# A change to a kernel

A Trainium2 kernel in Tile for eight cores. Each change is traced through the code before it is run; then its result is given, and at the end why.

## The inputs

From the reference program:

~~~python
D_MODEL = 1024
BATCH = 1
SEQ = 2048
DEPTH = 1
D_MIX = D_MODEL
D_MLSTM = D_MIX // 2
D_POOL = D_MIX - D_MLSTM
N_MLSTM_HEADS = 4
HEAD_DIM = D_MLSTM // N_MLSTM_HEADS
POOL_WINDOWS = (2, 4, 8, 16)
N_POOL_GROUPS = len(POOL_WINDOWS)
POOL_GROUP_DIM = D_POOL // N_POOL_GROUPS
N_DIRS = 2
N_GATE_COLS = N_DIRS * 2 * N_MLSTM_HEADS
D_IN_PROJ = 4 * D_MLSTM + N_GATE_COLS + D_POOL
D_FF = 4 * D_MODEL
CHUNK = 128
EPS = 1e-6
kernel_name = "hybrid_mlstm_pool_adaln_encoder"
_drawn_inputs = setup_float32
def setup_float32(seed: int = 0) -> dict:
    key = jax.random.key(0)
    ks = jax.random.split(key, 17)
    f32 = jnp.float32
    H = N_MLSTM_HEADS
    def nrm(k, shape, scale):
        return jax.random.normal(k, shape, f32) * scale
    x = nrm(ks[0], (BATCH, SEQ, D_MODEL), 1.0)
    c = nrm(ks[1], (BATCH, D_MODEL), 1.0)
    w_ada = nrm(ks[2], (DEPTH, D_MODEL, 6 * D_MODEL), D_MODEL ** -0.5)
    b_ada = nrm(ks[3], (DEPTH, 6 * D_MODEL), 0.02)
    g_mix = 1.0 + nrm(ks[4], (DEPTH, D_MODEL), 0.05)
    w_in = nrm(ks[5], (DEPTH, D_MODEL, D_IN_PROJ), D_MODEL ** -0.5)
    b_igate = nrm(ks[6], (DEPTH, N_DIRS, H), 0.1)
    b_fgate = (jnp.broadcast_to(jnp.linspace(3.0, 6.0, H, dtype=f32), (DEPTH, N_DIRS, H))
               + nrm(ks[7], (DEPTH, N_DIRS, H), 0.1))
    g_head = 1.0 + nrm(ks[8], (DEPTH, D_MLSTM), 0.05)
    w_pool = nrm(ks[9], (DEPTH, N_POOL_GROUPS, POOL_GROUP_DIM, POOL_GROUP_DIM), POOL_GROUP_DIM ** -0.5)
    pool_scale = 1.0 + nrm(ks[10], (DEPTH, D_POOL), 0.1)
    w_out = nrm(ks[11], (DEPTH, D_MIX, D_MODEL), D_MIX ** -0.5)
    g_ffn = 1.0 + nrm(ks[12], (DEPTH, D_MODEL), 0.05)
    w_ff1 = nrm(ks[13], (DEPTH, D_MODEL, D_FF), D_MODEL ** -0.5)
    w_ff2 = nrm(ks[14], (DEPTH, D_FF, D_MODEL), D_FF ** -0.5)
    g_final = 1.0 + nrm(ks[15], (D_MODEL,), 0.05)
    return {"x": x, "c": c, "w_ada": w_ada, "b_ada": b_ada, "g_mix": g_mix, "w_in": w_in,
            "b_igate": b_igate, "b_fgate": b_fgate, "g_head": g_head, "w_pool": w_pool,
            "pool_scale": pool_scale, "w_out": w_out, "g_ffn": g_ffn, "w_ff1": w_ff1,
            "w_ff2": w_ff2, "g_final": g_final}
def setup_float32(seed=0):
    import zlib
    import numpy as np
    out = dict(_drawn_inputs(seed))
    spreads = {}
    factors = {'b_igate': 8.0, 'g_head': 5.602}
    for name, (base, spread) in spreads.items():
        noise = np.random.default_rng([zlib.crc32(name.encode()), seed]).standard_normal(out[name].shape)
        drawn = base * np.exp(spread * noise) if base else spread * noise
        out[name] = __import__('jax').numpy.asarray(drawn.astype(out[name].dtype))
    for name, factor in factors.items():
        out[name] = (out[name] * factor).astype(out[name].dtype)
    return out
def setup_inputs():
    return {k: jnp.asarray(v).astype(jnp.bfloat16) for k, v in setup_float32(0).items()}
~~~

## The kernel

This version passes the check below. Parts that the changes do not touch are left out, as marked.

~~~python
import ml_dtypes
import numpy as np
from concourse import mybir
import concourse.bass as bass
from concourse.masks import make_identity
from concourse.libnrt import (
    TRN2_NUM_CORES_PER_NODE as NODE,
    PhysicalAddress,
    get_dma_mask_from_physical,
    logical_to_physical_core_id,
)
from concourse.kernels.custom_comms.operand import DstId, remote_transfer
BF = mybir.dt.bfloat16
F32 = mybir.dt.float32
AF = mybir.ActivationFunctionType
ALU = mybir.AluOpType
AX = mybir.AxisListType
ET = mybir.EngineType
G8 = [list(range(8))]
EPS = 1e-6
T = 256
WINS = (2, 4, 8, 16)
C_EDGE, C_LEFT, C_RIGHT, C_SEL, C_END = 10, 74, 82, 90, 346
def input_shard_spec():
    ax = ("core_a", "core_b", "hbm")
    return {
        "x": (None, ax, None),
        "c": (None, ax),
        "w_ada": (None, ax, None),
    }
# ... lines 31 to 48 left out
def _const_table():
    t = np.zeros((128, 1408), np.float32)
    i = np.arange(128)
    t[:, 0:128] = np.eye(128)
    t[:, 128:256] = np.where(i[:, None] <= i[None, :], 0.0, 1e30)
    t[:, 256:384] = np.where(i[:, None] >= i[None, :], 0.0, 1e30)
    s = t[:, 384:].reshape(128, 8, 128)
    for h in range(4):
        s[h, 2 * h, :] = 1.0
        s[32 + h, 2 * h + 1, :] = 1.0
    return t.astype(ml_dtypes.bfloat16)
def kernel(tc, ins, outs):
    nc = tc.nc
    V, S, G, PE, SP = nc.vector, nc.scalar, nc.gpsimd, nc.tensor, nc.sync
# ... lines 63 to 70 left out
    ):
        hcm = tc.sbuf_pool(name="phase1", bufs=1)
        hp = hcm.__enter__()
        def bank(dt=F32):
            return pp.tile([128, 512 if dt == F32 else 1024], dt, name="bank", tag="bank")
        c_col = hp.tile([128, 1], BF, name="c_col")
        SP.dma_start(out=c_col[:], in_=ins["c"].rearrange("o k -> k o"))
        wada1 = hp.tile([128, 2048], BF, name="wada1", tag="w4k")
        SP.dma_start(out=wada1[:], in_=ins["w_ada"][0, :, 0:2048])
        xt = hp.tile([128, 2, 1024], BF, name="xt")
        for t in range(2):
            S.dma_start(out=xt[:, t, :], in_=ins["x"][0, t * 128:(t + 1) * 128, :])
        cst = cp.tile([128, 1408], BF, name="cst")
        SP.dma_start(out=cst[:, 0:128], in_=ctable[:, 0:128])
        idb, mk, sel = cst[:, 0:128], cst[:, 128:384], cst[:, 384:1408].rearrange("p (h c) -> p h c", h=8)
        w_in = ins["w_in"][0].rearrange("(k p) n -> p k n", p=128)
        rows = hp.tile([76, 128], BF, name="rows")
# ... lines 88 to 92 left out
        wg0 = hp.tile([128, 8, 16], BF, name="wg0")
        SP.dma_start(out=wg0[:], in_=w_in[:, :, 2048:2064])
        gb = hp.tile([64, 2], BF, name="gb")
        V.memset(gb[:], 0.0)
        wg = hp.tile([128, 8, 2, 64], BF, name="wg")
# ... lines 98 to 102 left out
        ctab = hp.tile([128, C_END], F32, name="ctab")
        G.dma_start(out=ctab[:], in_=table[bass.ds(pid * 128, 128), :])
        ghr = hp.tile([128, 512], BF, name="ghr")
        onesb = cp.tile([128, 128], BF, name="onesb")
        V.memset(onesb[:], 1.0)
        warm = hp.tile([128, 512], BF, name="warm")
        V.memset(warm[:], 1.0)
        ones64 = hp.tile([64, 128], F32, name="ones64")
        V.memset(ones64[:], 1.0)
        epsc = cp.tile([128, 2], F32, name="epsc")
        V.memset(epsc[:, 0:1], EPS)
        V.memset(epsc[:, 1:2], 4.0 * EPS)
        me = hp.tile([64, 10], F32, name="me")
        V.memset(me[:], 0.0)
        v2 = hp.tile([128, 2, 4, 2, 65], BF, name="v2")
        G.memset(v2[:], 1.0)
        Mb = hp.tile([128, T], BF, name="Mb")
        V.memset(Mb[64:128, :], 0.0)
        dum = hp.tile([128, 4], F32, name="dum")
        def warmup(n):
            ps = bank()
            for i in range(n):
                PE.matmul(ps[:], lhsT=onesb[:], rhs=warm[:], start=True, stop=True)
        def gate(dst, after):
            V.tensor_copy(dst, after)
        warmup(8)
        th = hp.tile([128, 1], F32, name="th")
        S.activation(th[:], c_col[:], AF.Tanh, scale=0.5)
        cact = hp.tile([128, 1], BF, name="cact")
        V.scalar_tensor_tensor(out=cact[:], in0=th[:], scalar=1.0, in1=c_col[:], op0=ALU.add, op1=ALU.mult)
        id32 = hp.tile([128, 128], F32, name="id32")
        junk = hp.tile([128, 1024], BF, name="junk", tag="tagJ")
        rs = hp.tile([128, 4], F32, name="rs")
        ri = hp.tile([128, 2], F32, name="ri")
        S.activation(junk[:], xt[:, 0, :], AF.Square, accum_out=rs[:, 0:1])
        S.activation(dum[:, 0:1], th[:], AF.Sqrt, scale=0.0, bias=1.0)
        pm = bank()
        for j in range(16):
            PE.matmul(pm[:, j:j + 1], lhsT=wada1[:, j * 128:(j + 1) * 128], rhs=cact[:], start=True, stop=True)
        m1 = hp.tile([128, 16], F32, name="m1")
        V.tensor_scalar(out=m1[:], in0=pm[:, 0:16], scalar1=0.5, scalar2=None, op0=ALU.mult)
        g1 = hp.tile([128, 8, 16], F32, name="g1")
        with tc.collective(replica_groups=G8, shared_outs=[g1[:]], sems=1, stream="m1") as cc:
# ... lines 146 to 148 left out
        def load_win(nm, c0, after):
            w = wp.tile([128, 8, 512], BF, name=nm, tag=nm)
            gate(w[0:1, 0, 0:1], after)
            SP.dma_start(out=w[:], in_=w_in[:, :, c0:c0 + 512])
            win[nm] = w
        load_win("wv", 1024, m1[0:1, 0:1])
# ... lines 155 to 157 left out
        xT = cp.tile([128, 8, T], BF, name="xT")
        ptr = bank(BF)
        PE.transpose(ptr[:, 0:76], rows[:], idb[0:76, 0:76])
        junk2 = kp.tile([128, 1024], BF, name="junk2", tag="xn")
        S.activation(junk[:, 512:1024], xt[:, 1, 512:1024], AF.Square, accum_out=rs[:, 2:3])
        V.scalar_tensor_tensor(out=junk2[:, 0:512], in0=xt[:, 1, 0:512], scalar=1.0, in1=xt[:, 1, 0:512], op0=ALU.mult,
                               op1=ALU.mult, accum_out=rs[:, 1:2])
        S.activation(rs[:, 0:1], rs[:, 0:1], AF.Sqrt, scale=1.0 / 1024, bias=epsc[:, 0:1])
        V.tensor_tensor(out=rs[:, 1:2], in0=rs[:, 1:2], in1=rs[:, 2:3], op=ALU.add)
        S.activation(rs[:, 1:2], rs[:, 1:2], AF.Sqrt, scale=1.0 / 1024, bias=epsc[:, 0:1])
        S.activation(dum[:, 1:2], rs[:, 1:2], AF.Softplus, scale=0.0)
        xns = []
        for t in range(2):
            V.reciprocal(ri[:, t:t + 1], rs[:, t:t + 1])
            xn = kp.tile([128, 1024], BF, name="xn", tag="xn")
            V.tensor_scalar(out=xn[:], in0=xt[:, t, :], scalar1=ri[:, t:t + 1], scalar2=None, op0=ALU.mult)
            xns.append(xn)
        colv = cp.tile([128, 76], F32, name="colv")
        V.tensor_copy(colv[:], ptr[:, 0:76])
        pxs = []
        for t in range(2):
            pt = bank(BF)
            for k in range(8):
                PE.transpose(pt[:, k * 128:(k + 1) * 128], xt[:, t, k * 128:(k + 1) * 128], idb)
            pxs.append(pt)
        pts = [bank(BF), bank(BF)]
        for t in range(2):
            for k in range(8):
                PE.transpose(pts[k // 4][:, (k % 4) * 256 + t * 128:(k % 4) * 256 + (t + 1) * 128],
                             xns[t][:, k * 128:(k + 1) * 128], idb)
        md1 = hp.tile([128, 16], F32, name="md1")
        V.tensor_reduce(out=md1[:], in_=g1[:].rearrange("p r f -> p f r"), axis=AX.X, op=ALU.add)
        V.tensor_tensor(out=md1[:], in0=md1[:], in1=colv[:, 0:16], op=ALU.add)
        A1 = hp.tile([128, 8], F32, name="A1")
        V.scalar_tensor_tensor(out=A1[:], in0=md1[:, 8:16], scalar=1.0, in1=colv[:, 48:56], op0=ALU.add, op1=ALU.mult)
        hT = hp.tile([128, 8, T], BF, name="hT")
        for k in (0, 4, 1, 5, 2, 6, 3, 7):
            src = pts[k // 4][:, (k % 4) * 256:(k % 4) * 256 + 256]
            if k >= 4:
                S.activation(hT[:, k, :], src, AF.Identity, scale=A1[:, k:k + 1], bias=md1[:, k:k + 1])
            else:
                V.tensor_scalar(out=hT[:, k, :], in0=src, scalar1=A1[:, k:k + 1], scalar2=md1[:, k:k + 1],
                                op0=ALU.mult, op1=ALU.add)
        for ty in range(2):
            for d in range(2):
                G.tensor_copy(wg[:, :, 1 - ty, 32 * d:32 * d + 4], wg0[:, :, d * 8 + ty * 4:d * 8 + ty * 4 + 4])
        gb32 = hp.tile([64, 2], F32, name="gb32")
        G.tensor_copy(gb32[:, 0:1], gb[:, 0:1])
        G.tensor_scalar(out=gb32[:, 1:2], in0=gb[:, 1:2], scalar1=-1.0, scalar2=None, op0=ALU.mult)
        pg = bank()
        for i, k in enumerate((0, 4, 1, 5, 2, 6, 3, 7)):
            PE.matmul(pg[:, 0:256], lhsT=wg[:, k, :, :].rearrange("p a c -> p (a c)"), rhs=hT[:, k, :],
                      start=(i == 0), stop=(i == 7))
# ... lines 211 to 217 left out
        lf = hp.tile([64, T], F32, name="lf", tag="lf")
        S.activation(lf[:], pg[0:64, 0:256], AF.Softplus, scale=-1.0, bias=gb32[:, 1:2])
        S.activation(dum[0:64, 2:3], lf[:, 0:1], AF.Exp, scale=0.0)
        for t in range(2):
            S.activation(xT[:, :, t * 128:(t + 1) * 128], pxs[t][:].rearrange("p (k t) -> p k t", k=8), AF.Copy)
        B = hp.tile([64, T], F32, name="B")
        a = hp.tile([64, T], F32, name="a")
        Ml = hp.tile([64, T], F32, name="Ml")
        ab = hp.tile([64, 3], F32, name="ab")
        one = ones64[:, 0:1]
        V.tensor_copy(id32[:], idb)
        V.tensor_tensor_scan(out=B[0:32, :], data0=one[0:32, :].to_broadcast([32, T]), data1=lf[0:32, :], initial=0.0, op0=ALU.mult, op1=ALU.subtract)
        V.tensor_tensor_scan(out=B[32:64, ::-1], data0=one[32:64, :].to_broadcast([32, T]), data1=lf[32:64, ::-1], initial=0.0, op0=ALU.mult, op1=ALU.subtract)
        V.scalar_tensor_tensor(out=a[:], in0=pg[64:128, 0:256], scalar=gb32[:, 0:1], in1=B[:], op0=ALU.add, op1=ALU.subtract)
        V.tensor_tensor_scan(out=Ml[0:32, :], data0=a[0:32, :], data1=a[0:32, :], initial=-1e30, op0=ALU.max, op1=ALU.max)
        V.tensor_tensor_scan(out=Ml[32:64, ::-1], data0=a[32:64, ::-1], data1=a[32:64, ::-1], initial=-1e30, op0=ALU.max, op1=ALU.max)
# ... lines 234 to 237 left out
        nA = hp.tile([64, 1], F32, name="nA")
        V.tensor_scalar(out=nA[:], in0=ab[:, 0:1], scalar1=-1.0, scalar2=None, op0=ALU.mult)
        gab = hp.tile([64, 8, 2], F32, name="gab")
        with tc.collective(replica_groups=G8, shared_outs=[gab[:]], sems=1, stream="ab") as cc:
# ... lines 242 to 245 left out
        tcol = hp.tile([128, 3, 2, 64], F32, name="tcol")
        def to_cols(i, src):
            pt = bank()
            for t in range(2):
                PE.transpose(pt[:, t * 64:(t + 1) * 64], src[:, t * 128:(t + 1) * 128], id32[0:64, 0:64])
            V.tensor_copy(tcol[:, i, :, :], pt[:, 0:128].rearrange("p (t r) -> p t r", t=2))
        def v_evac(t):
            S.activation(v2[:, t, :, :, 0:64], pvs[t][:].rearrange("p (h a e) -> p h a e", h=4, a=2), AF.Copy)
        kT = hp.tile([128, 4, T], BF, name="kT")
        qT = hp.tile([128, 4, T], BF, name="qT")
        def feat_mm(w, pair, mid=None):
            ps = bank()
            for hh in range(2):
                h = pair * 2 + hh
                for k in range(8):
                    PE.matmul(ps[:, hh * 256:(hh + 1) * 256], lhsT=w[:, k, h * 128:(h + 1) * 128],
                              rhs=hT[:, k, :], start=(k == 0), stop=(k == 7))
                if hh == 0 and mid:
                    mid()
            return ps
        def feat_evac(dst, ps, pair, scale):
            S.activation(dst[:, 2 * pair:2 * pair + 2, :], ps[:].rearrange("p (a t) -> p a t", a=2), AF.Copy, scale=scale)
        ktm = hp.tile([128, 2, 4, 128], BF, name="ktm", tag="tagJ")
        vw = hp.tile([128, 2, 8, 130], BF, name="vw", tag="tagB")
        msg1 = hp.tile([128, 8, 130], BF, name="msg1", tag="msg")
        def ktm_tr(pair):
            pt = bank(BF)
            for t in range(2):
                for hh in range(2):
                    PE.transpose(pt[:, (t * 2 + hh) * 128:(t * 2 + hh + 1) * 128],
                                 kT[:, 2 * pair + hh, t * 128:(t + 1) * 128], idb)
            V.tensor_copy(ktm[:, :, 2 * pair:2 * pair + 2, :], pt[:, 0:512].rearrange("p (t h d) -> p t h d", t=2, h=2))
        def vw_mul(E, t, h, d):
            args = dict(out=vw[:, t, 2 * h + d, :], scalar=tcol[:, 0, t, 32 * d + h:32 * d + h + 1])
            src = v2[:, t, h, :, :].rearrange("p a e -> p (a e)")
            if E is S:
                S.activation(args["out"], src, AF.Copy, scale=args["scalar"])
            else:
                V.tensor_scalar(out=args["out"], in0=src, scalar1=args["scalar"], scalar2=None, op0=ALU.mult)
        def states(h):
            pst = bank()
            for d in range(2):
                for t in range(2):
                    PE.matmul(pst[:, d * 130:(d + 1) * 130], lhsT=ktm[:, t, h, :], rhs=vw[:, t, 2 * h + d, :],
                              start=(t == 0), stop=(t == 1))
            V.tensor_copy(msg1[:, 2 * h:2 * h + 2, :].rearrange("p a (d e) -> p d a e", d=2),
                          pst[:, 0:260].rearrange("p (d a e) -> p d a e", d=2, a=2))
        v_evac(0)
        wk = hp.tile([64, T], F32, name="wk", tag="lf")
        S.activation(wk[:], a[:], AF.Exp, bias=nA[:])
        v_evac(1)
        def cols01():
            to_cols(0, wk)
            to_cols(1, a)
        def vws(h, E):
            for t in range(2):
                for d in range(2):
                    vw_mul(E, t, h, d)
# ... lines 304 to 310 left out
        feat_evac(kT, pk1, 1, 1.0)
        V.tensor_tensor_scan(out=me[0:32, 1:9], data0=gab[0:32, :, 0], data1=gab[0:32, :, 1], initial=0.0, op0=ALU.max, op1=ALU.add)
        V.tensor_tensor_scan(out=me[32:64, 8:0:-1], data0=gab[32:64, ::-1, 0], data1=gab[32:64, ::-1, 1], initial=0.0, op0=ALU.max, op1=ALU.add)
        mej = hp.tile([64, 10], F32, name="mej")
        mi = hp.tile([64, 1], F32, name="mi")
        V.scalar_tensor_tensor(out=mej[:], in0=me[:], scalar=1.0, in1=ctab[0:64, 0:10], op0=ALU.mult, op1=ALU.mult,
                               accum_out=mi[:])
        V.tensor_scalar(out=Mb[0:64, :], in0=Ml[:], scalar1=mi[:], scalar2=None, op0=ALU.max)
        dg = hp.tile([64, 64], F32, name="dg")
        V.tensor_scalar(out=dg[:], in0=id32[0:64, 0:64], scalar1=mi[:], scalar2=None, op0=ALU.mult)
        cf = hp.tile([64, 2, 8], F32, name="cf")
        mx = hp.tile([64, 8], F32, name="mx")
# ... lines 323 to 326 left out
        V.tensor_tensor(out=cf[:, 1, :], in0=gab[:, :, 0], in1=mx[:], op=ALU.subtract)
        S.activation(cf[:], cf[:], AF.Exp)
        fl = hp.tile([64, T], F32, name="fl", tag="fl")
        V.tensor_tensor(out=fl[:], in0=B[:], in1=Mb[0:64, :], op=ALU.add)
        S.activation(fl[:], fl[:], AF.Exp, scale=-1.0)
        ktm_tr(0)
        def mid_q0():
            states(0)
            states(1)
            ktm_tr(1)
# ... lines 337 to 340 left out
        r1 = hp.tile([128, 8, 130], BF, name="r1")
# ... lines 342 to 344 left out
        pbc = bank()
        PE.matmul(pbc[:, 0:64], lhsT=ones64[:], rhs=dg[:], start=True, stop=True)
        mdc = hp.tile([128, 64], F32, name="mdc")
        V.tensor_copy(mdc[:], pbc[:, 0:64])
        pcf = bank()
        for d in range(2):
            PE.matmul(pcf[:, d * 16:(d + 1) * 16], lhsT=ctab[0:64, C_SEL + d * 128:C_SEL + (d + 1) * 128],
                      rhs=cf[:].rearrange("p a r -> p (a r)"), start=True, stop=True)
        cfb = hp.tile([128, 2, 2, 8], F32, name="cfb")
        V.tensor_copy(cfb[:].rearrange("p d a r -> p (d a r)"), pcf[:, 0:32])
        U = hp.tile([128, 4, 272], F32, name="U", tag="tagA")
        def u_proj(g):
            ps = bank()
            for k in range(8):
                PE.matmul(ps[:, 0:256], lhsT=win["wu"][:, k, g * 128:(g + 1) * 128], rhs=hT[:, k, :],
                          start=(k == 0), stop=(k == 7))
            S.activation(U[:, g, 8:264], ps[:, 0:256], AF.Copy)
        ws = hp.tile([128, 8, 384], BF, name="ws")
        qp = hp.tile([128, 8, T], BF, name="qp")
        def score_mm(h):
            pS = bank()
            for s in range(2):
                PE.matmul(pS[:, s * 256:(s + 1) * 256], lhsT=kT[:, h, s * 128:(s + 1) * 128], rhs=qT[:, h, :],
                          start=True, stop=True)
            pMs = []
            for d in range(2):
# ... lines 371 to 375 left out
                pMv = pM[:].rearrange("p (a t c) -> p a t c", a=2, t=2)
                PE.matmul(pMv[:, 0], lhsT=sel[:, hd, :], rhs=mrow, start=True, stop=True)
                PE.matmul(pMv[:, 1], lhsT=sel[:, hd, :], rhs=mrow, start=True, stop=False)
                PE.matmul(pMv[:, 1], lhsT=idb, rhs=mk[:, d * 128:(d + 1) * 128].unsqueeze(1).to_broadcast([128, 2, 128]),
                          start=False, stop=True)
                pMs.append(pM)
            return pS, pMs
        def score_act(h, d, pM):
            hd, row = 2 * h + d, 32 * d + h
            qv = qp[:, hd, :].rearrange("p (t c) -> p t c", t=2)
            if d:
                qv = qv[:, ::-1, :]
            S.activation(qv, pM[:, 0:256].rearrange("p (t c) -> p t c", t=2), AF.Exp, scale=-1.0, bias=mdc[:, row:row + 1])
            w = kp.tile([128, 384], BF, name="w", bufs=4)
            first, second = (0, 1) if d == 0 else (1, 0)
            S.activation(w[:, 0:256], pM[:, 128:384], AF.Exp, scale=-1.0, bias=tcol[:, 1, first, row:row + 1])
            S.activation(w[:, 256:384], pM[:, 384:512], AF.Exp, scale=-1.0, bias=tcol[:, 1, second, row:row + 1])
            return w
        def score_dve(h, d, pS, w):
            hd = 2 * h + d
            first, second = (0, 1) if d == 0 else (1, 0)
            sv = pS[:].rearrange("p (s t c) -> p s t c", s=2, t=2)
            E = G if h in (1, 2) else V
            E.tensor_tensor(out=qp[:, hd, :], in0=qp[:, hd, :], in1=qT[:, h, :], op=ALU.mult)
            scv = sv[:, first, ::-1, :] if d == 0 else sv[:, first, :, :]
            V.tensor_tensor(out=ws[:, hd, 0:256].rearrange("p (t c) -> p t c", t=2),
                            in0=w[:, 0:256].rearrange("p (t c) -> p t c", t=2), in1=scv, op=ALU.mult)
            V.tensor_tensor(out=ws[:, hd, 256:384], in0=w[:, 256:384], in1=sv[:, second, second, :], op=ALU.mult)
        def scores(h):
            pS, pMs = score_mm(h)
            wd = [score_act(h, d, pMs[d]) for d in range(2)]
            for d in range(2):
                score_dve(h, d, pS, wd[d])
# ... lines 409 to 417 left out
        um = hp.tile([128, 2, 4, 8], F32, name="um")
        G.tensor_copy(um[:, 0], U[:, :, 8:16])
        G.tensor_copy(um[:, 1], U[:, :, 256:264])
        gu = hp.tile([128, 8, 64], F32, name="gu")
# ... lines 422 to 425 left out
        rg = hp.tile([128, 2, 8, 65], F32, name="rg", tag="tagD")
        st = hp.tile([128, 2, 8, 65], F32, name="st", tag="tagC")
        G.memset(st[:, 0, 0, :], 0.0)
        G.memset(st[:, 1, 7, :], 0.0)
        for d in (1, 0):
            V.tensor_tensor(out=rg[:, d], in0=r1[:, :, d * 65:(d + 1) * 65],
                            in1=cfb[:, d, 1, :].unsqueeze(2).to_broadcast([128, 8, 65]), op=ALU.mult)
        msg2 = hp.tile([128, 8, 130], BF, name="msg2", tag="msg")
        for step in range(7):
            for d in range(2):
                i, n = (step, step + 1) if d == 0 else (7 - step, 6 - step)
                V.scalar_tensor_tensor(out=st[:, d, n, :], in0=st[:, d, i, :], scalar=cfb[:, d, 0, i:i + 1],
                                       in1=rg[:, d, i, :], op0=ALU.mult, op1=ALU.add)
        V.tensor_copy(msg2[:, :, 0:65], st[:, 0, :, :])
        V.tensor_copy(msg2[:, :, 65:130], st[:, 1, :, :])
        ci = hp.tile([128, 8, 130], BF, name="ci")
# ... lines 442 to 444 left out
        wada2 = wp.tile([128, 4096], BF, name="wada2", tag="wada2")
        wpl = wp.tile([128, 4, 128], BF, name="wpl")
        late = msg1[0:1, 7, 0:1]
        for w, src in ((wada2, ins["w_ada"][0, :, 2048:6144]), (ghr, ins["g_head"][0:1, :].to_broadcast([128, 512])),
                       (wpl, ins["w_pool"][0].rearrange("g c e -> c g e"))):
            G.tensor_copy(w[0:1, 0:1] if len(w.shape) == 2 else w[0:1, 0, 0:1], late)
# ... lines 451 to 458 left out
        for j in range(32):
            PE.matmul(pm2[:, j:j + 1], lhsT=wada2[:, j * 128:(j + 1) * 128], rhs=cact[:], start=True, stop=True)
        m2 = hp.tile([128, 32], F32, name="m2")
        V.tensor_scalar(out=m2[:], in0=pm2[:, 0:32], scalar1=0.5, scalar2=None, op0=ALU.mult)
        g2 = hp.tile([128, 8, 32], F32, name="g2")
        with tc.collective(replica_groups=G8, shared_outs=[g2[:]], sems=1, stream="m2") as cc:
            inc = cc.remote_dma_broadcast_einops(g2[:], m2[:], remote_sem=cc.sems[0], repeat="R p f -> S p R f")
            cc.wait_inc(cc.sems[0], inc, acquire=[g2[:]])
        wo = wp.tile([128, 8, 1024], BF, name="wo", tag="wo")
        w1v = ins["w_ff1"][0].rearrange("(k p) n -> p k n", p=128)
        w1a = wp.tile([128, 8, 2048], BF, name="w1a", tag="w1a")
# ... lines 470 to 477 left out
        so = hp.tile([128, 2, 512], F32, name="so", tag="tagD")
        def o_proj(t):
            ps = bank()
            for k in range(8):
                PE.matmul(ps[:], lhsT=hT[:, k, t * 128:(t + 1) * 128], rhs=win["wou"][:, k, :],
                          start=(k == 0), stop=(k == 7))
            S.activation(so[:, t, :], ps[:], AF.Tanh, scale=0.5)
        tl = hp.tile([128, 2, 32, 8], F32, name="tl", tag="w4k")
        for sd, (src0, c0) in enumerate(((32, C_LEFT), (0, C_RIGHT))):
            V.tensor_tensor(out=tl[:, sd], in0=gu[:, :, src0:src0 + 32].rearrange("p r f -> p f r"),
                            in1=ctab[:, c0:c0 + 8].unsqueeze(1).to_broadcast([128, 32, 8]), op=ALU.mult)
            dst = U[:, :, 0:8] if sd == 0 else U[:, :, 264:272]
            V.tensor_reduce(out=dst, in_=tl[:, sd].rearrange("p (g j) r -> p g j r", g=4), axis=AX.X, op=ALU.add)
        s2 = hp.tile([128, 4, 272], F32, name="s2", tag="tagB")
        s4 = hp.tile([128, 4, 272], F32, name="s4", tag="tagC")
        V.tensor_tensor(out=s2[:, :, 0:271], in0=U[:, :, 0:271], in1=U[:, :, 1:272], op=ALU.add)
        V.tensor_tensor(out=s4[:, 1:4, 0:269], in0=s2[:, 1:4, 0:269], in1=s2[:, 1:4, 2:271], op=ALU.add)
        def edges(g):
            src = (s2, s4, s2, s4)[g]
            o0, e0 = 8 - WINS[g] // 2, C_EDGE + g * 16
            ev = src[:, g, o0:o0 + 256].rearrange("p (b c) -> p b c", c=8)[:, ::31, :]
            G.tensor_tensor(out=ev, in0=ev, in1=ctab[:, e0:e0 + 16].rearrange("p (b c) -> p b c", c=8), op=ALU.mult)
        G.tensor_tensor(out=s2[:, 2:4, 0:265], in0=s4[:, 2:4, 0:265], in1=s4[:, 2:4, 4:269], op=ALU.add)
        G.tensor_tensor(out=s4[:, 3, 0:257], in0=s2[:, 3, 0:257], in1=s2[:, 3, 8:265], op=ALU.add)
        for g in range(4):
            edges(g)
# ... lines 504 to 507 left out
        o_proj(1)
        S.activation(dum[:, 3:4], epsc[:, 0:1], AF.Sqrt, scale=0.0, bias=1.0)
        YT = cp.tile([128, 8, T], BF, name="YT")
        def heads_mm(t):
            pd = bank()
            pn = [bank(), bank()]
            work = []
            for d in (1, 0):
                for h in range(4):
                    hd = 2 * h + d
                    if d == 0:
                        blocks = [(128, 0)] if t == 0 else [(0, 0), (256, 1)]
                    else:
                        blocks = [(256, 0), (0, 1)] if t == 0 else [(128, 1)]
                    ops = [(ws[:, hd, c0:c0 + 128], v2[:, s, h, :, :]) for c0, s in blocks]
                    ops.append((qp[:, hd, t * 128:(t + 1) * 128], ci[:, 2 * h:2 * h + 2, d * 65:(d + 1) * 65]))
                    work.append((d, h, ops))
            for d, h, ops in work:
                for i, (l, r) in enumerate(ops):
                    PE.matmul(pd[:, d * 4 + h:d * 4 + h + 1], lhsT=l, rhs=r[:, 0, 64:65], start=(i == 0),
                              stop=(i == len(ops) - 1))
            for d, h, ops in work:
                for i, (l, r) in enumerate(ops):
                    PE.matmul(pn[d][:, h * 128:(h + 1) * 128], lhsT=l, rhs=r[:, :, 0:64], start=(i == 0),
                              stop=(i == len(ops) - 1))
            return pn, pd
        hm2 = hp.tile([128, 2, 4, 128], F32, name="hm2", tag="w4k")
        hm, ssq = {0: hm2[:, 0], 1: hm2[:, 1]}, {}
        def heads_den(t, pd):
            pdv = pd[:, 0:8].rearrange("p (d h) -> p d h", d=2)
            flo = tcol[:, 2, t, :].rearrange("p (d r) -> p d r", d=2)[:, :, 0:4]
            dn = kp.tile([128, 2, 4], F32, name="dn")
            V.scalar_tensor_tensor(out=dn[:], in0=pdv, scalar=-1.0, in1=flo, op0=ALU.mult, op1=ALU.max)
            V.tensor_tensor(out=dn[:], in0=pdv, in1=dn[:], op=ALU.max)
            V.reciprocal(dn[:], dn[:])
            return dn
        def heads_div(t, pn, dn):
            hb = kp.tile([128, 4, 128], F32, name="hb", tag="f512", bufs=3)
            for h in range(4):
                S.activation(hb[:, h, :], pn[1][:, h * 128:(h + 1) * 128], AF.Copy, scale=dn[:, 1, h:h + 1])
                V.scalar_tensor_tensor(out=hm[t][:, h, :], in0=pn[0][:, h * 128:(h + 1) * 128], scalar=dn[:, 0, h:h + 1],
                                       in1=hb[:, h, :], op0=ALU.mult, op1=ALU.add)
        def heads_rms(t):
            ssq[t] = kp.tile([128, 4], F32, name="ssq")
            sq = kp.tile([128, 128], F32, name="sq")
            for h in range(4):
                S.activation(sq[:], hm[t][:, h, :], AF.Square, accum_out=ssq[t][:, h:h + 1])
            S.activation(ssq[t][:], ssq[t][:], AF.Sqrt, scale=4.0 / 128, bias=epsc[:, 1:2])
        def heads_out(t):
            V.reciprocal(ssq[t][:], ssq[t][:])
            ya = kp.tile([128, 4, 128], BF, name="ya")
            for h in range(4):
                V.scalar_tensor_tensor(out=ya[:, h, :], in0=hm[t][:, h, :], scalar=ssq[t][:, h:h + 1],
                                       in1=so[:, t, h * 128:(h + 1) * 128], op0=ALU.mult, op1=ALU.mult)
            return ya
        def heads_tr(t, ya):
            pt = bank(BF)
            for h in range(4):
                PE.transpose(pt[:, h * 128:(h + 1) * 128], ya[:, h, :], idb)
            src = pt[:, 0:512].rearrange("p (h t) -> p h t", h=4)
            S.activation(YT[:, 0:4, t * 128:(t + 1) * 128], src, AF.Copy)
        mix = hp.tile([128, 4, T], BF, name="mix", tag="tagJ")
        def pool_mix(g):
            wdw, src = WINS[g], (s2, s4, s2, s4)[g]
            o0 = 8 - wdw // 2
            V.scalar_tensor_tensor(out=mix[:, g, :], in0=src[:, g, o0:o0 + 256], scalar=1.0 / wdw, in1=U[:, g, 8:264],
                                   op0=ALU.mult, op1=ALU.subtract)
        def pool_mm(pair):
            ps = bank()
            for i in range(2):
                g = 2 * pair + i
                PE.matmul(ps[:, i * 256:(i + 1) * 256], lhsT=wpl[:, g, :], rhs=mix[:, g, :], start=True, stop=True)
            return ps
        def pool_evac(g, ps):
            src = ps[:, (g % 2) * 256:(g % 2 + 1) * 256]
            if g < 3:
                S.activation(YT[:, 4 + g, :], src, AF.Copy, scale=colv[:, 64 + g:65 + g])
            else:
                V.tensor_scalar(out=YT[:, 4 + g, :], in0=src, scalar1=colv[:, 64 + g:65 + g], scalar2=None, op0=ALU.mult)
        x1T = cp.tile([128, 8, T], F32, name="x1T")
        halves = [slice(0, 128), slice(128, 256)]
        def out_mm(ps, t, jj, ks):
            for q in range(4):
                j = jj * 4 + q
                for k in ks:
                    PE.matmul(ps[:, q * 128:(q + 1) * 128], lhsT=wo[:, k, j * 128:(j + 1) * 128], rhs=YT[:, k, halves[t]],
                              start=(q == 0 and k == 4), stop=(q == 3 and k == 3))
        pout = {}
        def out_pool(t, jj):
            pout[t, jj] = bank()
            out_mm(pout[t, jj], t, jj, range(4, 8))
        h0 = heads_mm(0)
        dn0 = heads_den(0, h0[1])
        for g in range(4):
            pool_mix(g)
        pp0, pp1 = pool_mm(0), pool_mm(1)
        h1 = heads_mm(1)
        heads_div(0, h0[0], dn0)
        for g, ps in ((2, pp1), (3, pp1), (0, pp0), (1, pp0)):
            pool_evac(g, ps)
        dn1 = heads_den(1, h1[1])
        heads_rms(0)
        V.scalar_tensor_tensor(out=so[:, 0, :], in0=so[:, 0, :], scalar=1.0, in1=ghr[:], op0=ALU.add, op1=ALU.mult)
        md2 = cp.tile([128, 32], F32, name="md2")
        V.tensor_reduce(out=md2[:], in_=g2[:].rearrange("p r f -> p f r"), axis=AX.X, op=ALU.add)
        V.tensor_tensor(out=md2[:], in0=md2[:], in1=colv[:, 16:48], op=ALU.add)
        A2 = cp.tile([128, 8], F32, name="A2")
        V.scalar_tensor_tensor(out=A2[:], in0=md2[:, 16:24], scalar=1.0, in1=colv[:, 56:64], op0=ALU.add, op1=ALU.mult)
        ya0 = heads_out(0)
        out_pool(0, 0)
        out_pool(0, 1)
        heads_tr(0, ya0)
        heads_div(1, h1[0], dn1)
        V.scalar_tensor_tensor(out=so[:, 1, :], in0=so[:, 1, :], scalar=1.0, in1=ghr[:], op0=ALU.add, op1=ALU.mult)
        heads_rms(1)
        out_pool(1, 0)
        out_mm(pout[0, 0], 0, 0, range(4))
        out_mm(pout[0, 1], 0, 1, range(4))
        out_pool(1, 1)
        sqbs = [wp.tile([128, 8, 128], BF, name=f"sqb{t}", tag=("wv", "wk")[t]) for t in range(2)]
        def out_evac(t, jj):
            sl = halves[t]
            for q in range(4):
                j = jj * 4 + q
                V.scalar_tensor_tensor(out=x1T[:, j, sl], in0=pout[t, jj][:, q * 128:(q + 1) * 128], scalar=md2[:, j:j + 1],
                                       in1=xT[:, j, sl], op0=ALU.mult, op1=ALU.add)
                if q % 2:
                    S.activation(sqbs[t][:, j - 1:j + 1, :], x1T[:, j - 1:j + 1, sl], AF.Square)
        def norm2_mm(t):
            pr = bank()
            for j in range(8):
                PE.matmul(pr[:, 0:128], lhsT=onesb[:], rhs=sqbs[t][:, j, :], start=(j == 0), stop=(j == 7))
            return pr
        out_evac(0, 0)
        out_evac(0, 1)
        rb2 = wp.tile([128, 2, 128], F32, name="rb2", tag="wq")
        rbs = [rb2[:, 0], rb2[:, 1]]
        def norm2_rstd(t):
            pr = norm2_mm(t)
            S.activation(rbs[t], pr[:, 0:128], AF.Sqrt, scale=1.0 / 1024, bias=epsc[:, 0:1])
            V.reciprocal(rbs[t], rbs[t])
        ya1 = heads_out(1)
        norm2_rstd(0)
        heads_tr(1, ya1)
        hcm.__exit__(None, None, None)
        lcm = tc.sbuf_pool(name="phase2", bufs=1, reuse_waits="tile")
        lp = lcm.__enter__()
        w1b = lp.tile([128, 8, 2048], BF, name="w1b", tag="w1b")
        for j in range(4):
            SP.dma_start(out=w1b[:, :, j * 512:(j + 1) * 512], in_=w1v[:, :, 2048 + j * 512:2560 + j * 512])
        def w1s(m, k):
            return w1a[:, k, m * 128:(m + 1) * 128] if m < 16 else w1b[:, k, (m - 16) * 128:(m - 15) * 128]
        h2T = lp.tile([128, 8, T], BF, name="h2T", tag="h2T")
        def norm2(t):
            sl = halves[t]
            rb = rbs[t]
            for jj in range(2):
                tmp = kp.tile([128, 4, 128], F32, name="h2tmp", tag="f512", bufs=3)
                for q in range(4):
                    j = jj * 4 + q
                    V.scalar_tensor_tensor(out=tmp[:, q, :], in0=x1T[:, j, sl], scalar=A2[:, j:j + 1], in1=rb,
                                           op0=ALU.mult, op1=ALU.mult)
                    S.activation(h2T[:, j, sl], tmp[:, q, :], AF.Identity, bias=md2[:, 8 + j:9 + j])
        aT = lp.tile([128, 32, T], BF, name="aT")
        def ff1(ms, sl, n):
            ps = bank()
            for i, m in enumerate(ms):
                for k in range(8):
                    PE.matmul(ps[:, i * n:(i + 1) * n], lhsT=w1s(m, k), rhs=h2T[:, k, sl], start=(k == 0), stop=(k == 7))
            r = kp.tile([128, 512], F32, name="r", tag="f512", bufs=3)
            S.activation(r[:], ps[:], AF.Relu)
            rv = r[:].rearrange("p (a t) -> p a t", t=n)
            V.tensor_tensor(out=aT[:, ms[0]:ms[-1] + 1, sl], in0=rv, in1=rv, op=ALU.mult)
        out_mm(pout[1, 0], 1, 0, range(4))
        out_mm(pout[1, 1], 1, 1, range(4))
        norm2(0)
        out_evac(1, 0)
        out_evac(1, 1)
        ff1([0, 1, 2, 3], halves[0], 128)
        norm2_rstd(1)
        norm2(1)
        ff1([4, 5, 6, 7], halves[0], 128)
        ff1([8, 9, 10, 11], halves[0], 128)
        for m0 in (0, 4, 8):
            ff1([m0, m0 + 1, m0 + 2, m0 + 3], halves[1], 128)
        w2v = ins["w_ff2"][0].rearrange("(k p) n -> p k n", p=128)
        w2p, m0 = [], 0
        for tag, n in (("wada2", 4), ("wv", 4), ("wk", 4), ("wq", 4), ("wu", 4), ("wou", 4), ("wo", 8)):
            w2p.append((m0, n, wp.tile([128, n, 1024], BF, name=f"w2_{tag}", tag=tag)))
            m0 += n
        w2s = [(w2t, j) for _, n, w2t in w2p for j in range(n)]
        for cb in range(2):
            for m0, n, w2t in w2p:
                SP.dma_start(out=w2t[:, :, cb * 512:(cb + 1) * 512], in_=w2v[:, m0:m0 + n, cb * 512:(cb + 1) * 512])
        for mp in range(6, 16):
            ff1([2 * mp, 2 * mp + 1], slice(0, 256), 256)
        og = wp.tile([128, 16, 1024], BF, name="og", tag="w1a")
        out_v = outs[0][0].rearrange("(r t) d -> t r d", r=8)
        def chunk_mm(j, sl, n):
            ps = bank()
            for m in range(32):
                w2t, i = w2s[m]
                PE.matmul(ps[:, 0:n], lhsT=w2t[:, i, j * 128:(j + 1) * 128], rhs=aT[:, m, sl],
                          start=(m == 0), stop=(m == 31))
            return ps
        def send(ci_, c0, n, ob, nh):
            p0, s0 = c0 % 128, c0 // 128 * 8
            fs = [slice(h * 1024 // nh, (h + 1) * 1024 // nh) for h in range(nh)]
            parts = [og[p0:p0 + n, s0:s0 + 8, f] for f in fs]
            with tc.collective(replica_groups=G8, shared_outs=parts, sems=nh, stream=f"o{ci_}") as cc:
                for arm in tc.SwitchCoreId([ET.Pool], n=4 * NODE):
                    r = arm.logical % 8
                    dst = logical_to_physical_core_id((arm.logical - r) % NODE, arm.node_id_4, trn_type="TRN2")
                    pa = PhysicalAddress.from_phys(dst)
                    mask = get_dma_mask_from_physical(arm.pa.phys, dst)
                    for h, f in enumerate(fs):
                        cc.remote_dma_fused([remote_transfer(dst_ids=[DstId(rid=pa.rid, pnc=pa.pnc)], dma_engine_mask=mask,
                                                             remote_sem=cc.sems[h].sem, src=ob[0:n, f],
                                                             dst=og[p0:p0 + n, s0 + r, f])])
                    if r == 0:
                        total = 0
                        for p in range(8):
                            ph = logical_to_physical_core_id((arm.logical + p) % NODE, arm.node_id_4, trn_type="TRN2")
                            total += bin(get_dma_mask_from_physical(ph, dst)).count("1")
                        for h in range(nh):
                            cc.wait_inc(cc.sems[h], total, acquire=[parts[h]])
            for arm in tc.SwitchCoreId([ET.SP], n=4 * NODE):
                if arm.logical % 8 == 0:
                    for h, f in enumerate(fs):
                        SP.dma_start(out=out_v[c0:c0 + n, :, f], in_=parts[h])
        def chunk(ci_, c0, n, previous):
            sl = slice(c0, c0 + n)
            sqf = lp.tile([128, 8, 128], BF, name="sqf", tag="sqb", bufs=2)
            xg = lp.tile([128, 8, 128], BF, name="xg", tag="xg", bufs=2)
            po = [bank(BF)]
            po = po * 2 if n == 128 else po + [bank(BF)]
            pss = bank()
            def collect(j):
                PE.matmul(pss[0:n, 0:128], lhsT=sqf[:, j, 0:n], rhs=onesb[:], start=(j == 0), stop=(j == 7))
                PE.transpose(po[j // 4][0:n, j * 128:(j + 1) * 128], xg[:, j, 0:n], idb)
            for j in range(8):
                ps = chunk_mm(j, sl, n)
                if j == 0 and previous:
                    previous()
                x2 = kp.tile([128, 128], F32, name="x2", tag="x2", bufs=2)
                V.scalar_tensor_tensor(out=x2[:, 0:n], in0=ps[:, 0:n], scalar=md2[:, 24 + j:25 + j], in1=x1T[:, j, sl],
                                       op0=ALU.mult, op1=ALU.add)
                S.activation(sqf[:, j, 0:n], x2[:, 0:n], AF.Square)
                V.tensor_scalar(out=xg[:, j, 0:n], in0=x2[:, 0:n], scalar1=colv[:, 68 + j:69 + j], scalar2=None, op0=ALU.mult)
                if j > 1:
                    collect(j - 2)
            def finish():
                collect(6)
                collect(7)
                rf = kp.tile([128, 1], F32, name="rf")
                S.activation(rf[0:n, :], pss[0:n, 0:1], AF.Sqrt, scale=1.0 / 1024, bias=epsc[0:n, 0:1])
                V.reciprocal(rf[0:n, :], rf[0:n, :])
                ob = kp.tile([128, 1024], BF, name="ob", tag="xn")
                V.tensor_scalar(out=ob[0:n, 0:512], in0=po[0][0:n, 0:512], scalar1=rf[0:n, :], scalar2=None, op0=ALU.mult)
                if n == 128:
                    V.tensor_scalar(out=ob[0:n, 512:1024], in0=po[1][0:n, 512:1024], scalar1=rf[0:n, :], scalar2=None,
                                    op0=ALU.mult)
                else:
                    S.activation(ob[0:n, 512:1024], po[1][0:n, 512:1024], AF.Copy, scale=rf[0:n, :])
                send(ci_, c0, n, ob, 2 if ci_ else 1)
            return finish
        previous = None
        for ci_, (c0, n) in enumerate(((0, 128), (128, 96), (224, 32))):
            previous = chunk(ci_, c0, n, previous)
        previous()
        lcm.__exit__(None, None, None)
~~~

## The check

Each version is built for the chip and then run in the instruction-level simulator with its race detector on. The run must end, and the outputs must be finite and agree with the reference within bounds. A version can fail by a data race, a semaphore race, a deadlock, NaN or inf, wrong values, a read of memory that it has not written, or a refusal by the build. The simulator fills memory that was never written with NaN and refuses most reads of bytes that still belong to an earlier tile. Tile gives a tile its slot at its first write; tiles of one tag take their slots in the order in which the code first writes them, while other ready work may be reordered; a deadlock over slots is found when the kernel is built. The race detector takes semaphore waits and drains, with what follows from them, as order. Queue order serves between TensorE's matmuls and transposes, except in the row-tile case below; on another engine it does not order a compute instruction's write after an earlier compute instruction's read, whatever the distance. It also counts as data races, when nothing orders them, two engines on one PSUM bank and 32-partition quadrant, reads included; two matmuls from different row tiles of one tiling mode into one bank and quadrant; and two Pool instructions in which different Q7 cores both read or both write the same 16 partitions, the cores being counted from each operand's start partition. A wait on an engine's compute instruction covers its earlier compute instructions. Most reads of SBUF or PSUM bytes last written under another tensor's name are refused, padding included.

## Change 1, to the kernel above

~~~diff
--- before.py
+++ after.py
@@ -541,12 +541,15 @@
             V.tensor_tensor(out=dn[:], in0=pdv, in1=dn[:], op=ALU.max)
             V.reciprocal(dn[:], dn[:])
             return dn
-        def heads_div(t, pn, dn):
-            hb = kp.tile([128, 4, 128], F32, name="hb", tag="f512", bufs=3)
+        hbs = {}
+        def heads_back(t, pn, dn):
+            hbs[t] = kp.tile([128, 4, 128], F32, name="hb", tag="f512", bufs=3)
             for h in range(4):
-                S.activation(hb[:, h, :], pn[1][:, h * 128:(h + 1) * 128], AF.Copy, scale=dn[:, 1, h:h + 1])
+                S.activation(hbs[t][:, h, :], pn[1][:, h * 128:(h + 1) * 128], AF.Copy, scale=dn[:, 1, h:h + 1])
+        def heads_add(t, pn, dn):
+            for h in range(4):
                 V.scalar_tensor_tensor(out=hm[t][:, h, :], in0=pn[0][:, h * 128:(h + 1) * 128], scalar=dn[:, 0, h:h + 1],
-                                       in1=hb[:, h, :], op0=ALU.mult, op1=ALU.add)
+                                       in1=hbs[t][:, h, :], op0=ALU.mult, op1=ALU.add)
         def heads_rms(t):
             ssq[t] = kp.tile([128, 4], F32, name="ssq")
             sq = kp.tile([128, 128], F32, name="sq")
@@ -602,11 +605,13 @@
             pool_mix(g)
         pp0, pp1 = pool_mm(0), pool_mm(1)
         h1 = heads_mm(1)
-        heads_div(0, h0[0], dn0)
+        heads_back(0, h0[0], dn0)
+        heads_add(0, h0[0], dn0)
         for g, ps in ((2, pp1), (3, pp1), (0, pp0), (1, pp0)):
             pool_evac(g, ps)
         dn1 = heads_den(1, h1[1])
         heads_rms(0)
+        heads_back(1, h1[0], dn1)
         V.scalar_tensor_tensor(out=so[:, 0, :], in0=so[:, 0, :], scalar=1.0, in1=ghr[:], op0=ALU.add, op1=ALU.mult)
         md2 = cp.tile([128, 32], F32, name="md2")
         V.tensor_reduce(out=md2[:], in_=g2[:].rearrange("p r f -> p f r"), axis=AX.X, op=ALU.add)
@@ -617,12 +622,14 @@
         out_pool(0, 0)
         out_pool(0, 1)
         heads_tr(0, ya0)
-        heads_div(1, h1[0], dn1)
+        heads_add(1, h1[0], dn1)
         V.scalar_tensor_tensor(out=so[:, 1, :], in0=so[:, 1, :], scalar=1.0, in1=ghr[:], op0=ALU.add, op1=ALU.mult)
         heads_rms(1)
         out_pool(1, 0)
         out_mm(pout[0, 0], 0, 0, range(4))
         out_mm(pout[0, 1], 0, 1, range(4))
+        ya1 = heads_out(1)
+        heads_tr(1, ya1)
         out_pool(1, 1)
         sqbs = [wp.tile([128, 8, 128], BF, name=f"sqb{t}", tag=("wv", "wk")[t]) for t in range(2)]
         def out_evac(t, jj):
@@ -646,9 +653,9 @@
             pr = norm2_mm(t)
             S.activation(rbs[t], pr[:, 0:128], AF.Sqrt, scale=1.0 / 1024, bias=epsc[:, 0:1])
             V.reciprocal(rbs[t], rbs[t])
-        ya1 = heads_out(1)
+        out_mm(pout[1, 0], 1, 0, range(4))
         norm2_rstd(0)
-        heads_tr(1, ya1)
+        out_mm(pout[1, 1], 1, 1, range(4))
         hcm.__exit__(None, None, None)
         lcm = tc.sbuf_pool(name="phase2", bufs=1, reuse_waits="tile")
         lp = lcm.__enter__()
@@ -678,17 +685,15 @@
             S.activation(r[:], ps[:], AF.Relu)
             rv = r[:].rearrange("p (a t) -> p a t", t=n)
             V.tensor_tensor(out=aT[:, ms[0]:ms[-1] + 1, sl], in0=rv, in1=rv, op=ALU.mult)
-        out_mm(pout[1, 0], 1, 0, range(4))
-        out_mm(pout[1, 1], 1, 1, range(4))
         norm2(0)
         out_evac(1, 0)
         out_evac(1, 1)
         ff1([0, 1, 2, 3], halves[0], 128)
         norm2_rstd(1)
         norm2(1)
-        ff1([4, 5, 6, 7], halves[0], 128)
-        ff1([8, 9, 10, 11], halves[0], 128)
-        for m0 in (0, 4, 8):
+        for m0 in (4, 8, 12):
+            ff1([m0, m0 + 1, m0 + 2, m0 + 3], halves[0], 128)
+        for m0 in (0, 4, 8, 12):
             ff1([m0, m0 + 1, m0 + 2, m0 + 3], halves[1], 128)
         w2v = ins["w_ff2"][0].rearrange("(k p) n -> p k n", p=128)
         w2p, m0 = [], 0
@@ -699,7 +704,7 @@
         for cb in range(2):
             for m0, n, w2t in w2p:
                 SP.dma_start(out=w2t[:, :, cb * 512:(cb + 1) * 512], in_=w2v[:, m0:m0 + n, cb * 512:(cb + 1) * 512])
-        for mp in range(6, 16):
+        for mp in range(8, 16):
             ff1([2 * mp, 2 * mp + 1], slice(0, 256), 256)
         og = wp.tile([128, 16, 1024], BF, name="og", tag="w1a")
         out_v = outs[0][0].rearrange("(r t) d -> t r d", r=8)
@@ -743,8 +748,11 @@
             po = po * 2 if n == 128 else po + [bank(BF)]
             pss = bank()
             def collect(j):
-                PE.matmul(pss[0:n, 0:128], lhsT=sqf[:, j, 0:n], rhs=onesb[:], start=(j == 0), stop=(j == 7))
-                PE.transpose(po[j // 4][0:n, j * 128:(j + 1) * 128], xg[:, j, 0:n], idb)
+                rp = 128 // n
+                sw = sqf[:, j, 0:n].unsqueeze(1).to_broadcast([128, rp, n])
+                xw = xg[:, j, 0:n].unsqueeze(1).to_broadcast([128, rp, n])
+                PE.matmul(pss[0:rp * n, 0:1], lhsT=sw, rhs=onesb[:, 0:1], start=(j == 0), stop=(j == 7))
+                PE.matmul(po[j // 4][0:rp * n, j * 128:(j + 1) * 128], lhsT=xw, rhs=idb, is_transpose=True)
             for j in range(8):
                 ps = chunk_mm(j, sl, n)
                 if j == 0 and previous:
@@ -772,7 +780,7 @@
                 send(ci_, c0, n, ob, 2 if ci_ else 1)
             return finish
         previous = None
-        for ci_, (c0, n) in enumerate(((0, 128), (128, 96), (224, 32))):
+        for ci_, (c0, n) in enumerate(((0, 128), (128, 64), (192, 64))):
             previous = chunk(ci_, c0, n, previous)
         previous()
         lcm.__exit__(None, None, None)
~~~

### Trace

1. The hunks, in order.
 - `heads_div` is split into `heads_back` (ScalarE, pn[1] to `hbs[t]`, tag "f512") and `heads_add` (VectorE, pn[0] to `hm[t]`).
 - The calls for t=0 run back to back. `heads_back(1)` moves up behind `heads_rms(0)`.
 - `heads_add(1)` takes the old place. `heads_out(1)` and `heads_tr(1)` (one bank) move ahead of `out_pool(1, 1)`.
 - The second halves of `out_mm` for pout[1,0] and pout[1,1] move to either side of `norm2_rstd(0)`, ahead of `hcm.__exit__`.
 - The ff1 loops are regrouped over m, the paired loop from mp=8.
 - `collect` gets a broadcast stationary operand, a one-column sum, and `matmul(..., is_transpose=True)`.
 - The chunks become (0,128), (128,64), (192,64).

2. Does the split of `heads_div` keep its data? `heads_back(t)` writes `hbs[t][:, h, :]` for h=0..3 and `heads_add(t)` reads the same four slices under the same tile. `hbs` is filled before each read: back(0), add(0), back(1), add(1). `dn1` is returned by `heads_den(1, h1[1])`, printed before `heads_back(1)`. Closed by those call lines.

3. Can tag "f512" with bufs=3 block? First writes run hb0, hb1, h2tmp for jj=0, h2tmp for jj=1, then `r`. hb0's last reader is `heads_add(0)`, ahead of hb1. The fourth tile needs hb0's slot, free long before; the fifth needs hb1's, last read in `heads_add(1)`, before `norm2(0)`. No slot waits on a later instruction.

4. PSUM banks around the heads. The pool line is left out, so its count is not assumed. First writes: pd0, pn0[1], pn0[0], pp0, pp1, pd1, pn1[1], pn1[0], pout00, pout01, pt0, pout10, pt1, pout11, pr0. The only swap is that pt1 now comes before pout11 and pr0.
 - Old code at pr0 held pout10 and pout11 open, and pt1 came after it with those two open.
 - New code at pt1 holds pout00, pout01, pout10, and at pout11 the same three plus perhaps pt1, so five with pout11. Eight banks of 2 KiB exist, and h0, pp and h1 already name eight tiles with none of them released by a TensorE instruction.
 - pt1 is freed by ScalarE's copy into YT, which needs only pt1. pd1 and both pn1 are freed by den(1), back(1) and add(1), all printed earlier.
 No cycle appears.

5. Can the engine queues wait in a ring? TensorE reaches `heads_tr(1)` and waits for ya1; VectorE's `heads_out(1)` waits for ScalarE's `heads_rms(1)`, which waits for `heads_add(1)`, which waits for `heads_back(1)` and h1's matmuls. Those matmuls stand earlier on TensorE. ScalarE's `heads_back(1)` waits for dn1, printed earlier on VectorE. Each arrow points backward in the program.

6. The moved `out_mm`. Start is set at `q == 0 and k == 4`, so only `out_pool`'s first matmul clears pout[1,jj]; the later call has ks 0..3 and adds. As the Trainium skill's PSUM page states, a matmul without the first flag overwrites where the bit is clear and adds where it is set: q=1..3 overwrite at k=4 and add afterwards. Banks are separate tiles, so pr0's start clears another bank. YT[:, 0:4, 128:256] is written by `heads_tr(1)`, now before both calls. `wo`, `YT`, `x1T`, `md2` and `xT` are in wp or cp, so closing phase1 does not take them; `so`, `hm2` are last read before the exit.

7. ff1 coverage. halves[0]: m 0..3, then 4..15. halves[1]: 0,4,8,12, giving 0..15. Full width: mp=8 gives 16,17; mp=15 gives 30,31. Every aT[:, 0:32, 0:256] element is written once. For n=128, four m fill 512 columns; for n=256, two do. `w1s` uses w1a for m<16, so w1a's last read is now the halves[1] group at m=12..15, ahead of `og` taking that tag. w1b's DMAs come before every m>=16. Closed.

8. `collect` at n=128: rp=1, the broadcast shape is [128,1,128], both po entries are one bank, eight 128-column bf16 transposes fill its 1024 elements. pss[0:128,0:1] accumulates over j=0..7, start only at j=0.
 At n=64: rp=2, sw is [128,2,64] with step 0 on the middle dimension, 128 columns; output partitions 0..127. Row p and row p+64 both hold token p. `finish` reads rows 0..63 only. j=0..3 go to po[0] columns 0..511, j=4..7 to po[1] columns 512..1023, as the read slices expect.

9. Is that stationary operand legal? Partition comes from dim 0, stepping one row, and later dims are element steps in that partition, which is the SBUF page's rule; nothing steps across partitions. A step-0 dimension already occurs in a moving operand (`mk...to_broadcast`). No printed line gives LDWEIGHTS a three-dimensional one, since `wg` is flattened first, and the Trainium skill does not forbid it. Contraction is 128 and output 128 partitions, so one row tile. The builder's acceptance remains the open risk.

10. Does the direct transpose match `PE.transpose`? The skill's TensorE page gives out = in.T @ identity; `lhsT=xw, rhs=idb` is that, bf16 into a BF bank. Each output run is 128 two-byte elements at an even 256-byte offset, so the word pairing holds. No start is passed; a 2-byte transpose never accumulates, so its value does not depend on that. `sqf` and `xg` are read only at 0:n, columns written for each j before `collect(j)`.

11. Is pss read where it was not written? Old width 128 columns; the only reader takes `pss[0:n, 0:1]`, column 0, which is written. Single-column matmuls already exist for `pm`.

12. Sends. c0=128: p0=0, s0=8. c0=192: p0=64, s0=8, so og[64:128, 8:16] against og[0:64, 8:16]: disjoint, covering 128 partitions. `out_v[192:256]` ends at T=256. `total` counts mask bits and does not use n. `finish` for n=64 has VectorE on po[0] and ScalarE on po[1], separate banks.

13. Live banks across chunks: po[0] and pss of the next chunk are first written in `collect(0)` at j=2, and po[1] in `collect(4)` at j=6, after `previous()` at j=0, with the same tile count as for n=96 and n=32. Nothing deadlocks.

14. Weighing: all data, slots and semaphore counts close. The riskiest new access is the step-0 stationary operand of step 9, closed as far as print shows by `to_broadcast([128, rp, n])` matching `0:rp * n` output rows. The forecast is a pass, with a build refusal the main alternative.

Verdict before the run: it passes the check (chance of passing: 80 in 100).

### Result

The version was refused by the build.

~~~text
AssertionError: matmul: the stationary operand (lhsT) lowers to [[1024, 128], [0, 2], [1, 64]], which must be a [K, M] pattern with exactly one free dimension (got 3 dims including the partition dim); slice or rearrange lhsT so its free dims merge (the compiler back end: "RHS AP can only have one free dimension")
~~~

## Trying a fix

The message refuses a stationary operand with two free dimensions, the risk that step 9 left open. In `[[1024, 128], [0, 2], [1, 64]]`, 1024 is the 8*128 row of `sqf` or `xg`, 2 is `rp = 128 // n` at n=64, and 64 is n. The added `to_broadcast([128, rp, n])` in `sw` and `xw` brings this about: a step of 0 cannot merge with a run of step 1. At n=128, rp is 1, so a plain run of 128 remains. A repair can supply 128 stationary columns as one run, holding the n tokens rp times. Both tiles already have 128 columns per j, so the repeat can stand where they are written, in the Square and the `tensor_scalar`, whose inputs may repeat. Narrowing the operand would undo the change's full width. `xw` has the same slip and is mended too.

~~~diff
--- before.py
+++ after.py
@@ -749,9 +749,6 @@
             pss = bank()
             def collect(j):
-                rp = 128 // n
-                sw = sqf[:, j, 0:n].unsqueeze(1).to_broadcast([128, rp, n])
-                xw = xg[:, j, 0:n].unsqueeze(1).to_broadcast([128, rp, n])
-                PE.matmul(pss[0:rp * n, 0:1], lhsT=sw, rhs=onesb[:, 0:1], start=(j == 0), stop=(j == 7))
-                PE.matmul(po[j // 4][0:rp * n, j * 128:(j + 1) * 128], lhsT=xw, rhs=idb, is_transpose=True)
+                PE.matmul(pss[:, 0:1], lhsT=sqf[:, j, :], rhs=onesb[:, 0:1], start=(j == 0), stop=(j == 7))
+                PE.matmul(po[j // 4][:, j * 128:(j + 1) * 128], lhsT=xg[:, j, :], rhs=idb, is_transpose=True)
             for j in range(8):
                 ps = chunk_mm(j, sl, n)
@@ -761,6 +758,8 @@
                 V.scalar_tensor_tensor(out=x2[:, 0:n], in0=ps[:, 0:n], scalar=md2[:, 24 + j:25 + j], in1=x1T[:, j, sl],
                                        op0=ALU.mult, op1=ALU.add)
-                S.activation(sqf[:, j, 0:n], x2[:, 0:n], AF.Square)
-                V.tensor_scalar(out=xg[:, j, 0:n], in0=x2[:, 0:n], scalar1=colv[:, 68 + j:69 + j], scalar2=None, op0=ALU.mult)
+                xr = x2[:, 0:n].unsqueeze(1).to_broadcast([128, 128 // n, n])
+                S.activation(sqf[:, j, :].rearrange("p (r c) -> p r c", c=n), xr, AF.Square)
+                V.tensor_scalar(out=xg[:, j, :].rearrange("p (r c) -> p r c", c=n), in0=xr,
+                                scalar1=colv[:, 68 + j:69 + j], scalar2=None, op0=ALU.mult)
                 if j > 1:
                     collect(j - 2)
~~~

Each stationary operand is now one run of 128 columns, every one written before `collect(j)`, since n is 128 or 64 and divides 128. Rows 0:n of both outputs hold the same values as intended. No tile grows and no slot order changes. The new risks are a ScalarE input with a step of 0, and a fault in the moved `out_mm` or `heads_tr` calls, or in the direct transpose, that the refusal hid. A pass is clearly likelier. Chance of passing: 85 in 100.

The patched version passed the check.

The run confirms that the patch cures the fault: the build takes both stationary operands and the check passes, though the patched version was not run on a chip. It does not prove alone the moved `out_mm` calls, the regrouped `ff1` or the direct transpose, which only passed together. The patch keeps the full width and adds no order. It gives up narrow writes: at n=64 ScalarE and VectorE now write 128 columns per j.

## Why change 1 failed

The rule that decides the case comes from the build's message: the stationary operand of a matmul may have one free dimension beside its partitions. Before the change `lhsT=sqf[:, j, 0:n]` and the transpose's `xg[:, j, 0:n]` kept to it for each n, because a plain slice of the last dimension is one run of adjacent elements, whatever its length.

On a chip. The build refuses this version, so no program exists and nothing reaches a chip.

The trace in hindsight. Step 9 went wrong. It noticed that "No printed line gives LDWEIGHTS a three-dimensional one, since `wg` is flattened first", then leaned on "the Trainium skill does not forbid it" and left the builder's acceptance open. Step 14 then closed that risk with `to_broadcast([128, rp, n])` matching `0:rp * n`, which compares element counts and says nothing of dimensions.

Lowering the operand by hand for n = 64 would have shown two free dimensions. The printed hints were there: `rearrange("p a c -> p (a c)")` on `wg`, and plain slices or whole tiles as the other printed `lhsT` operands. The precedent it cites, `mk...to_broadcast`, is a moving operand and lends nothing to a stationary one.

Steps 7, 8 and 12 hold in their recounts: the m coverage, the 128 output rows with `0:n` read, and p0 = 64 with s0 = 8. The run of the patched version showed no second fault behind the refusal.

To carry over. When a change gives a matmul a broadcast or rearranged `lhsT`, write out its lowered step and count pairs for each size and check that the free dimensions merge into one; a broadcast accepted as a moving operand does not show that it is accepted as a stationary one.
